# A change to a kernel

A Trainium2 kernel in raw Bass for eight cores. Each change is traced through the code before it is run; then its result is given, and at the end why.

## The inputs

From the reference program:

~~~python
D_MODEL = 1024
BATCH = 1
SEQ = 128
DEPTH = 1
DEC_BATCH = 1
DEC_SEQ = 1024
PAST_LEN = 128
GRID_W = 64
N_ATT_HEADS = 8
ATT_HEAD_DIM = 64
ATT_WIDTH = N_ATT_HEADS * ATT_HEAD_DIM
WIN_ROWS = 8
WIN_COLS = 16
N_ML_HEADS = 4
ML_HEAD_DIM = 128
ML_WIDTH = N_ML_HEADS * ML_HEAD_DIM
MIX_WIDTH = ATT_WIDTH + ML_WIDTH
N_GATES = 4 * N_ML_HEADS
PROJ_WIDTH = 3 * ATT_WIDTH + 4 * ML_WIDTH + N_GATES
ML_CHUNK = 64
D_FF = 2816
CONV_WIDTH = 3
ROPE_THETA = 10000.0
Q_BLOCK = 128
EPS = 1e-6
kernel_name = 'hybrid_natten_mlstm_prefix_dit_step'
_drawn_inputs = setup_inputs
def setup_inputs(seed: int = 0) -> dict:
    key = jax.random.key(seed)
    ks = jax.random.split(key, 26)
    f32 = jnp.float32
    def nrm(k, shape, s=1.0):
        return jax.random.normal(k, shape, f32) * s
    L = DEPTH
    i_bias = nrm(ks[0], (L, 2, 1, N_ML_HEADS), 0.1)
    f_bias = jnp.linspace(3.0, 6.0, N_ML_HEADS, dtype=f32) + nrm(ks[1], (L, 2, 1, N_ML_HEADS), 0.1)
    b_gate = jnp.concatenate([i_bias, f_bias], axis=2).reshape(L, N_GATES)
    return {
        'x_prompt': nrm(ks[2], (BATCH, SEQ, D_MODEL)),
        'x_sample': nrm(ks[3], (DEC_BATCH, DEC_SEQ, D_MODEL)),
        'cache_k': nrm(ks[4], (DEC_BATCH, L, PAST_LEN, N_ATT_HEADS, ATT_HEAD_DIM)),
        'cache_v': nrm(ks[5], (DEC_BATCH, L, PAST_LEN, N_ATT_HEADS, ATT_HEAD_DIM)),
        'state_C': nrm(ks[6], (DEC_BATCH, L, 2, N_ML_HEADS, ML_HEAD_DIM, ML_HEAD_DIM), 0.1),
        'state_n': nrm(ks[7], (DEC_BATCH, L, 2, N_ML_HEADS, ML_HEAD_DIM), 0.1),
        'state_m': nrm(ks[8], (DEC_BATCH, L, 2, N_ML_HEADS), 0.5),
        'c': nrm(ks[9], (DEC_BATCH, D_MODEL)),
        'c_ctx': nrm(ks[10], (D_MODEL,)),
        'w_mod': nrm(ks[11], (L, D_MODEL, 6 * D_MODEL), 0.5 * D_MODEL ** -0.5),
        'b_mod': nrm(ks[12], (L, 6 * D_MODEL), 0.02),
        'norm1_g': 1.0 + nrm(ks[13], (L, D_MODEL), 0.02),
        'norm2_g': 1.0 + nrm(ks[14], (L, D_MODEL), 0.02),
        'w_in': nrm(ks[15], (L, D_MODEL, PROJ_WIDTH), D_MODEL ** -0.5),
        'b_gate': b_gate,
        'q_norm_g': 1.0 + nrm(ks[16], (L, ATT_HEAD_DIM), 0.02),
        'k_norm_g': 1.0 + nrm(ks[17], (L, ATT_HEAD_DIM), 0.02),
        'rpb': nrm(ks[18], (L, N_ATT_HEADS, 2 * WIN_ROWS - 1, 2 * WIN_COLS - 1), 0.1),
        'ml_norm_g': 1.0 + nrm(ks[19], (L, ML_WIDTH), 0.02),
        'w_out': nrm(ks[20], (L, MIX_WIDTH, D_MODEL), MIX_WIDTH ** -0.5),
        'w_up': nrm(ks[21], (L, D_MODEL, 2 * D_FF), D_MODEL ** -0.5),
        'conv_w': nrm(ks[22], (L, CONV_WIDTH, 2 * D_FF), CONV_WIDTH ** -0.5),
        'conv_b': nrm(ks[23], (L, 2 * D_FF), 0.02),
        'w_down': nrm(ks[24], (L, D_FF, D_MODEL), D_FF ** -0.5),
    }
def setup_inputs(seed=0):
    import zlib
    import numpy as np
    out = dict(_drawn_inputs(seed))
    spreads = {}
    factors = {'cache_k': 4.542,
     'cache_v': 3.4,
     'state_C': 8.0,
     'state_n': 8.0,
     'state_m': 8.0,
     'norm2_g': 8.0,
     'q_norm_g': 8.0,
     'k_norm_g': 8.203,
     'rpb': 49.611,
     'ml_norm_g': 25.117,
     'conv_b': 8.0}
    for name, (base, spread) in spreads.items():
        noise = np.random.default_rng([zlib.crc32(name.encode()), seed]).standard_normal(out[name].shape)
        drawn = base * np.exp(spread * noise) if base else spread * noise
        out[name] = __import__('jax').numpy.asarray(drawn.astype(out[name].dtype))
    for name, factor in factors.items():
        out[name] = (out[name] * factor).astype(out[name].dtype)
    return out
~~~

## The kernel

This version passes the check below. Parts that the changes do not touch are left out, as marked.

~~~python
from contextlib import ExitStack
import concourse.bass as bass
from concourse import mybir
F32 = mybir.dt.float32
F32R = mybir.dt.float32r
ALU = mybir.AluOpType
ACT = mybir.ActivationFunctionType
AX = mybir.AxisListType
CORES = 8
P = 128
D = 1024
KT = D // P
# ... lines 13 to 27 left out
BLK = 512
# ... lines 29 to 32 left out
NEAR = 5 * P
TOK = 8 * P
TT = TOK // P
NT = NEAR // P
# ... lines 37 to 50 left out
S, S_MIX, S_END = 10, 10, 14
R, R_END, R_START = 12, 26, 12
WHOLE = (KT - 2, KT - 1)
def stream_order():
    out, at = [], [0]
    def mod(*blocks):
        out.extend(("m", b, k) for k in range(KT) for b in blocks)
# ... lines 58 to 87 left out
    slot, before, last = [], [], {}
# ... lines 89 to 227 left out
def keep_busy(pe, out, ones, n):
    for j in range(n):
        pe.matmul(out, ones, ones, start=True, stop=True)
# ... lines 231 to 237 left out
MATS = {}
# ... lines 239 to 241 left out
def project(nc, io, keep, w, right):
    with ExitStack() as ctx, ExitStack() as far:
# ... lines 244 to 257 left out
        keep["kT"] = kT = right.enter_context(nc.sbuf_tensor("keysT", [P, HP, KEYS], F32, side="right"))
        keep["v_at"] = v_at = right.enter_context(nc.sbuf_tensor("values", [P, AT, AW], F32, side="right"))
# ... lines 260 to 281 left out
        ak_sum = sb("pj_ak_sum", [P, NT, AH])
# ... lines 283 to 289 left out
        spare = ps("pj_spare", BLK)
# ... lines 291 to 309 left out
        mod_read = sem("pj_mod_read")
# ... lines 311 to 324 left out
        kv_done = sem("pj_kv_done")
        kv_read = sem("pj_kv_read")
        k_rope = sem("pj_k_rope")
        own_read = sem("pj_own_read")
        own_sum = sem("pj_own_sum")
        swap_done = sem("pj_swap_done")
        ak_done = sem("pj_ak_done")
        ak_squared = sem("pj_ak_squared")
        ak_summed = sem("pj_ak_summed")
        ak_rstd = sem("pj_ak_rstd")
        ak_scaled = sem("pj_ak_scaled")
        ak_turned = sem("pj_ak_turned")
        ak_read = sem("pj_ak_read")
        rms_in = sem("pj_rms_in")
        rms_sum = sem("pj_rms_sum")
        rms_rstd = sem("pj_rms_rstd")
        av_done = sem("pj_av_done")
        av_read = sem("pj_av_read")
        context_in = sem("pj_context_in")
        vec_link = sem("pj_vec_link")
        act_link = sem("pj_act_link")
        pool_link = sem("pj_pool_link")
        block = ctx.enter_context(nc.Block())
        SMALL = 16 * 6
        KV_BANKS = 5
        ones, ident = keep["ones"], mats[:, MATS["ident"]]
        def near_or_far(k, t):
            if t < NT:
                return [h_near[:, k, part, t * P:(t + 1) * P] for part in range(2)]
            return [h_far[:, k, part, t * P - NEAR:(t + 1) * P - NEAR] for part in range(2)]
        @block.sync
        def _(sp):
            def load_x(j, tokens, done):
                sp.dma_start(xT[:, 2 * j:2 * j + 2, tokens], io["xT"][:, 2 * j:2 * j + 2, tokens]).then_inc(done[j], 16)
            for j in range(4):
                load_x(j, slice(0, NEAR), near_in)
            w.load(sp, PLACE["m", 4, 0])
            for j in range(4):
                load_x(j, slice(NEAR, TOK), far_in)
            w.load(sp, PLACE["m", 10, 0] + R)
        @block.gpsimd
        def _(pool):
            link = Links(pool, pool_link)
            w.pool(pool, range(GATE_N + KT))
            pool.wait_ge(w.released, IN_AT[MK] + KT)
            pool.dma_start(kT[:, :, NEAR:], io["cache_kT"]).then_inc(context_in, 16)
            pool.dma_start(v_at[:, NT, :], io["cache_v"]).then_inc(context_in, 16)
            for t in range(NT):
                pool.wait_ge(ak_summed, t + 1)
                link.wait(pool.tensor_scalar(ak_sum[:, t, :], ak_sum[:, t, :], 1.0 / AD, EPS, ALU.mult, ALU.add))
                pool.tensor_tensor(ak_sum[:, t, :], ak_sum[:, t, :], half[:, :], ALU.pow).then_inc(ak_rstd, 1)
            pool.wait_ge(context_in, 32)
        def wait_kv(eng, b, t):
            if t == TT - 1:
                eng.wait_ge(w.released, IN_AT[b] + KT)
            else:
                eng.wait_ge(kv_done, (TT - 1) * (b - MV) + t + 1)
        def mod_out(blocks):
            at = slice(4 * blocks[0], 4 * blocks[-1] + 4)
            return (spare if blocks[0] < 8 else two)[:, at], at
        def mod_row_bank(b):
            return unit[0][0:1, :]
        def kv_bank(n):
            return (unit[0][:, :], unit[1][:, :], unit[2][:, :], two[:, 0:BLK], two[:, BLK:])[n % KV_BANKS]
        def own_banks(b):
            a = [rows[:, 0:BLK], rows[:, BLK:], unit[0][:, :], spare[:, :]] if b == MO else [two[:, 0:BLK], two[:, BLK:], unit[1][:, :], unit[2][:, :]]
            return [x[:, 0:2 * OWN] for x in a]
        def rms_cuts():
            n = 2 * OWN
            return [(slice(0, n), unit[0][:, 0:n]), (slice(n, 2 * n), spare[:, 0:n])]
        def token_bank(t):
            return (rows[:, 0:BLK], rows[:, BLK:], two[:, BLK:])[t % 3]
        def wait_tile(eng, b, t, done):
            if t == NT - 1:
                eng.wait_ge(w.released, IN_AT[b] + KT)
            else:
                eng.wait_ge(done, t + 1)
        @block.tensor
        def _(pe):
            def mod_slices(b, ks):
# ... lines 405 to 413 stand in the diff
                    if b not in MOD_ON_TENSOR:
                        pe.wait_ge(w.mod_used, (mod_turn(b) + 1) * KT)
                    row = b in MOD_ON_TENSOR
                    for j in range(4):
                        at = slice(j * P, (j + 1) * P)
                        part = mod_row_at[:, at] if row else acc[mod_turn(b) % 2][:, at]
                        mm = pe.matmul(mod_out((b,))[0][:, j:j + 1], part, ones[0:1 if row else P, 0:1], start=True, stop=True)
                    mm.then_inc(cols_done, 1)
            pe.wait_ge(ones_set, 1)
            pe.wait_ge(silu_c, 1)
            for j in range(KT // 2):
                pe.wait_ge(added, j + 1)
                for at in (slice(0, BLK), slice(BLK, NEAR)):
                    mm = pe.matmul(two[:, at], ones[:, :], sq_sum[j % 2][:, at], start=(j == 0), stop=(j == KT // 2 - 1))
                mm.then_inc(summed, 1)
            mod_slices(1, range(KT))
            mod_columns(0, 1)
            def gate_product(out, tokens, k, h, first, last):
                i = k // 4
                at = slice(k % 4 * P, k % 4 * P + P)
                return three(pe, out, w.parts(i, at), (h[:, k, 0, tokens], h[:, k, 1, tokens]), first, last)
            def gates_near(ks):
                for k in ks:
                    if k % 4 == 0:
                        w.wait_low(pe, k // 4)
                    pe.wait_ge(h_lo_near, k + 1)
                    gate_product(rows[:, 0:BLK], slice(0, BLK), k, h_near, k == 0, k == KT - 1)
                    gate_product(rows[:, BLK:NEAR], slice(BLK, NEAR), k, h_near, k == 0, False)
            def gates_far():
                for k in range(KT):
                    pe.wait_ge(h_lo_far, k + 1)
                    mm = gate_product(rows[:, NEAR:TOK], slice(0, FAR), k, h_far, False, k == KT - 1)
                    if k % 4 == 3:
                        mm.then_inc(w.released, 1)
            def sum_far():
                pe.wait_ge(far_added, KT - 1)
                pe.wait_ge(mod_read, 4)
                pe.matmul(spare[:, P:P + FAR], ones[:, :], far_sum, start=True, stop=True).then_inc(far_summed, 1)
            def token_tile(b, t, bank, last, ks=range(KT)):
                for k in ks:
                    if t == 0:
                        w.wait_low(pe, IN_AT[b] + k)
                    mm = three(pe, bank, near_or_far(k, t), w.parts(IN_AT[b] + k), k == 0, k == KT - 1)
                    if last:
                        mm.then_inc(w.released, 1)
                return mm
            def kv_block(b, first=0, between=lambda t: None):
                for t in range(first, TT):
                    n = TT * (b - MV) + t
                    if n >= KV_BANKS:
                        pe.wait_ge(kv_read, n - KV_BANKS + 1)
                    mm = token_tile(b, t, kv_bank(n), t == TT - 1)
                    if t < TT - 1:
                        mm.then_inc(kv_done, 1)
                    between(t)
            def own_block(b):
                for k in range(KT):
                    w.wait_low(pe, IN_AT[b] + k)
                    for c, bank in enumerate(own_banks(b)):
                        at = slice(c * P, c * P + P)
                        mm = pair(pe, bank, w.parts(IN_AT[b] + k, at), h_near[:, k, :, 0:OWN], k == 0, k == KT - 1)
                    mm.then_inc(w.released, 1)
            def rms_sums():
                pe.wait_ge(rms_in, 1)
                for at, bank in rms_cuts():
                    mm = pe.matmul(bank, mats[:, MATS["pairs"]], rms_sq[:, at], start=True, stop=True)
                mm.then_inc(rms_sum, 1)
            def ak_turn(t):
                pe.wait_ge(ak_scaled, t + 1)
                if t >= 2:
                    pe.wait_ge(ak_read, t - 1)
                for hp in range(HP):
                    mm = pe.transpose(unit[1 + t % 2][:, hp * P:(hp + 1) * P], ak_norm[t % 2][:, hp * P:(hp + 1) * P], ident)
                mm.then_inc(ak_turned, 1)
# ... lines 488 to 499 stand in the diff
                    mm = token_tile(MV, t, kv_bank(t), False, [k])
                    if k == KT - 1:
                        mm.then_inc(kv_done, 1)
                if k == KT // 2 + 1:
                    sum_far()
                gates_near([k])
            gates_far()
            kv_block(MV, KV_BANKS)
            def turn_weights():
                pe.wait_ge(weigh, 1)
                pe.wait_ge(own_rows, 1)
                for t in range(1, TT):
                    pe.transpose(rows[:, (t - 1) * RW:t * RW], run[:, t * P:(t + 1) * P], ident[0:RW, 0:RW])
                for t in range(2):
                    mm = pe.transpose(rows[:, (TT - 1 + t) * RW:(TT + t) * RW], nat[:, 0, t * P:(t + 1) * P], ident[0:RW, 0:RW])
                mm.then_inc(turned, 1)
            def beside_keys(t):
                for b, at in ((4, 1), (5, 4), (6, 5), (7, TT - 1)):
                    if t == at:
                        mod_columns(b)
                if t == 3:
                    turn_weights()
            kv_block(MK, 0, beside_keys)
            pe.wait_ge(kv_read, 2 * TT - 1)
            own_block(MQ)
            pe.wait_ge(kv_read, 2 * TT)
            pe.wait_ge(turned_read, 1)
            pe.wait_ge(mod_read, 8)
            own_block(MO)
            pe.wait_ge(own_sum, 4)
            own_block(AQ)
            pe.wait_ge(own_sum, 8)
            def wait_bank(n):
                if n == 2:
                    pe.wait_ge(own_sum, 12)
                elif n >= 3:
                    pe.wait_ge(*((ak_scaled, n - 2) if n - 3 < NT else (av_read, n - 2 - NT)))
            for t in range(NT):
                wait_bank(t)
                mm = token_tile(AK, t, token_bank(t), t == NT - 1)
                if t < NT - 1:
                    mm.then_inc(ak_done, 1)
                if t == 0:
                    for at, bank in rms_cuts():
                        mm = pe.matmul(bank, mats[:, MATS["swap"]], keep["q_ml"][:, :, :].rearrange("p h n -> p (h n)")[:, at], start=True, stop=True)
                    mm.then_inc(swap_done, 1)
                if t == 2:
                    rms_sums()
                if t >= 2:
                    ak_turn(t - 2)
            for t in range(NT):
                wait_bank(NT + t)
                mm = token_tile(AV, t, token_bank(NT + t), t == NT - 1)
                if t < NT - 1:
                    mm.then_inc(av_done, 1)
                if t < 2:
# ... lines 556 to 562 stand in the diff
            link = Links(act, act_link)
            act.dma_start(cols[:, :], io["cols"]).then_inc(cols_in, 16)
            act.wait_ge(cols_in, 16)
            act.activation(csilu[:, :], cols[:, COLS["c"]], ACT.Silu).then_inc(silu_c, 1)
            for k in range(KT):
                act.wait_ge(near_in[k // 2], 16)
                if k >= 2:
                    act.wait_ge(added, k // 2)
                act.activation(sq[k % 2], xT[:, k, 0:NEAR], ACT.Square).then_inc(squared, 1)
            act.wait_ge(summed, KT // 2)
            link.wait(act.activation(rstd[:, 0:NEAR], two[:, 0:NEAR], ACT.Ln, scale=1.0 / D, bias=keep["eps"][:, 0:1]))
            act.activation(rstd[:, 0:NEAR], rstd[:, 0:NEAR], ACT.Exp, scale=-0.5).then_inc(rstd_done, 1)
            act.wait_ge(w.mod_taken, KT)
            act.activation(mod_row_at, mod_row_bank(1), ACT.Copy).then_inc(mod_row, 1)
            def set_h(k, tokens, hi, hi_done, done):
                at = dict(scale=gain[:, k:k + 1], bias=modc[:, mod_at(SH1, k):mod_at(SH1, k) + 1])
                act.activation(hi[:, k, 0, :], xT[:, k, tokens], ACT.Identity, **at).then_inc(hi_done, 1)
                act.wait_ge(hi_done, k + 1)
                act.activation(xT[:, k, tokens], xT[:, k, tokens], ACT.Identity, **at).then_inc(done, 1)
            def near(k):
                act.wait_ge(scaled, k + 1)
                act.wait_ge(gained, k // (KT // 2) + 1)
                set_h(k, slice(0, NEAR), h_near, h_hi, h_set)
            def square_far(k):
                act.wait_ge(far_in[k // 2], 16)
                if k >= FAR_RING:
                    act.wait_ge(far_added, max(k - FAR_RING, 1))
                act.activation(far_sq[k % FAR_RING], xT[:, k, NEAR:], ACT.Square).then_inc(far_squared, 1)
            w.act(act, range(3))
            near(0)
            w.act(act, range(3, 5))
            near(1)
            w.act(act, [5])
            near(2)
            near(3)
            for to, name in ((mats[:, :], "mats"), (cos[:, :, :, :], "cos"), (sin[:, :, :, :], "sin"), (keep["pick"][:, :, :], "pick")):
                act.dma_start(to, io[name]).then_inc(small_in, 16)
            w.act(act, range(GATE_N + KT // 2, GATE_N + KT))
            for k in range(FAR_RING):
                square_far(k)
            near(4)
            near(5)
            square_far(4)
            square_far(5)
            near(6)
            square_far(6)
            square_far(7)
            near(7)
            act.wait_ge(far_summed, 1)
            link.wait(act.activation(rstd[:, NEAR:], spare[:, P:P + FAR], ACT.Ln, scale=1.0 / D, bias=keep["eps"][:, 0:1]))
            act.activation(rstd[:, NEAR:], rstd[:, NEAR:], ACT.Exp, scale=-0.5).then_inc(far_rstd, 1)
            for k in range(KT):
                act.wait_ge(far_scaled, k + 1)
                set_h(k, slice(NEAR, TOK), h_far, far_hi, far_shifted)
            for to, name in ((li, "mask_i"), (lf, "mask_f")):
                act.dma_start(to, io[name]).then_inc(small_in, 16)
            def take_v(t):
                n = t
                wait_kv(act, MV, t)
                act.wait_ge(ones_set, 2)
                act.activation(v_ml[:, t, :, 0:MD], kv_bank(n).rearrange("p (h n) -> p h n", h=MH), ACT.Copy).then_inc(kv_read, 1)
            def take_k(t):
                n = TT + t
                wait_kv(act, MK, t)
                if t >= 2:
                    act.wait_ge(k_rope, t - 1)
                act.activation(k_raw[t % 2], kv_bank(n), ACT.Copy, scale=MD ** -0.5).then_inc(kv_read, 1)
            take_v(0)
            take_v(1)
            act.wait_ge(soft_in, 1)
            link.wait(act.activation(row_tmp, row_tmp, ACT.Exp, scale=-1.0))
            act.activation(row_tmp, row_tmp, ACT.Ln, bias=1.0).then_inc(soft_out, 1)
            take_v(2)
            take_v(3)
            for t in range(4, TT - 1):
                take_v(t)
            w.act(act, block_of(MK))
            take_v(TT - 1)
            act.wait_ge(state_m, 1)
            act.activation(run[:, OWN:], li[:, OWN:], ACT.Exp, bias=tiny[:, 3:4]).then_inc(weigh, 1)
# ... lines 643 to 676 left out
            def take_av(t):
                wait_tile(act, AV, t, av_done)
                act.activation(v_at[:, t, :], token_bank(NT + t), ACT.Copy).then_inc(av_read, 1)
# ... lines 680 to 693 left out
            for t in range(NT):
                take_av(t)
                if t < 2:
                    take_ak(NT - 2 + t)
        @block.vector
        def _(dve):
# ... lines 700 to 702 left out
            dve.memset(ones[:, :], 1.0).then_inc(ones_set, 1)
# ... lines 704 to 723 left out
            def mod_take(*blocks):
                dve.wait_ge(cols_done, blocks[-1] + 1)
                bank, at = mod_out(blocks)
                dve.tensor_tensor(modc[:, at], bank, cols[:, COLS["b_mod"]][:, at], ALU.add).then_inc(mod_read, len(blocks))
# ... lines 728 to 743 left out
            def gain_of(part):
                mod_take(2 * part, 2 * part + 1)
                dve.wait_ge(mod_read, 2 * part + 2)
# ... lines 747 to 912 left out
def mix(nc, io, keep, w):
    with ExitStack() as ctx:
# ... lines 915 to 918 left out
        cols, mats, ones, pick = keep["cols"], keep["mats"], keep["ones"], keep["pick"]
# ... lines 920 to 963 left out
        both = sem("mx_both")
# ... lines 965 to 1026 left out
        def _(pe):
# ... lines 1028 to 1044 left out
            def read_out(n):
# ... lines 1046 to 1052 left out
                for part, (v, c) in enumerate((([v_ml[:, t, h, 0:MD] for t in range(2)], state[:, r, h, 0:MD]), ([ones[:, :]] * 2, n_rep[n % 2][:, :]))):
# ... lines 1054 to 1098 left out
            def head_sums(c):
# ... lines 1100 to 1102 left out
                pe.matmul(one[3][:, 0:2 * OWN], ones[:, :], hsq[:, 2 * c:2 * c + 2, :].rearrange("p h n -> p (h n)"), start=True, stop=True).then_inc(h_sum, 1)
# ... lines 1104 to 1117 left out
            for n in range(UNITS + 3):
# ... lines 1119 to 1124 left out
                if n >= UNITS:
                    keep_busy(pe, big[0][:, 0:P], ones[:, :], 4)
# ... lines 1127 to 1130 left out
            keep_busy(pe, big[0][:, 0:P], ones[:, :], 10)
        @block.scalar
        def _(act):
# ... lines 1134 to 1142 left out
            def spread_n(n):
# ... lines 1144 to 1146 left out
                act.activation(n_rep[n % 2][:, :], ones[:, :], ACT.Identity, scale=state[:, n % 2, n // 2, MD:HD]).then_inc(n_done, 1)
# ... lines 1148 to 1290 left out
def finish(nc, io, keep, w):
    with w.more, ExitStack() as ctx:
# ... lines 1293 to 1366 left out
        def _(pe):
# ... lines 1368 to 1392 left out
            for k in range(KT):
                pe.wait_ge(squared, k + 1)
                mm = pe.matmul(banks[0][:, 0, 0:OWN], keep["ones"][:, :], sq[:, k, :], start=(k == 0), stop=(k == KT - 1))
            mm.then_inc(summed, 1)
            for j in range(KT):
                mm = pe.matmul(banks[1][:, 0, j:j + 1], keep["mod_acc"][j // 4][:, j % 4 * P:(j % 4 + 1) * P], keep["ones"][:, 0:1], start=True, stop=True)
            mm.then_inc(g2_out, 1)
            keep_busy(pe, banks[1][:, 1, 0:P], keep["ones"][:, :], 9)
# ... lines 1401 to 1489 left out
        def _(dve):
# ... lines 1491 to 1501 left out
            def gated_by_columns(out, acc, gate, done, x, cols_done, end, beside=lambda k: None):
                for c in range(4):
                    dve.wait_ge(*((cols_done, c + 1) if c < 3 else (w.released, end)))
                    gated(out, [4 + c], acc, gate, done, x)
                    beside(4 + c)
# ... lines 1507 to 1594 left out
    before, after = np.arange(a - 1, -1, -1), np.arange(e, LAT)
    nb, na = a - lo, hi - e
    return np.concatenate([np.arange(a, e), before[:nb], after[:na], before[nb:], after[na:]])
def core_constants(core):
# ... lines 1599 to 1601 left out
    cos, sin = np.ones((TOK, 2, 32), f), np.zeros((TOK, 2, 32), f)
# ... lines 1603 to 1622 left out
    pairs = np.kron(np.eye(2, dtype=f), np.ones((AD, AD), f))
# ... lines 1624 to 1685 left out
    for core in range(CORES):
# ... lines 1687 to 1702 left out
def program(nc, io):
    with ExitStack() as ctx, ExitStack() as right:
        keep = {}
        def keeping(name, shape, dt=F32, to=ctx):
            keep[name] = to.enter_context(nc.sbuf_tensor("keep_" + name, shape, dt))
        w = Weights(nc, ctx, io)
        keeping("cols", [P, N_COLS])
        keeping("ones", [P, P])
# ... lines 1711 to 1751 left out
~~~

## The check

Each version is built for the chip and then run in the instruction-level simulator with its race detector on. The run must end, and the outputs must be finite and agree with the reference within bounds. A version can fail by a data race, a semaphore race, a deadlock, NaN or inf, wrong values, a read of memory that it has not written, or a refusal by the build. The simulator fills memory that was never written with NaN and refuses most reads of bytes that still belong to an earlier tile.

## Change 1, to the kernel above

~~~diff
--- before.py
+++ after.py
@@ -405,9 +405,9 @@
                 for k in ks:
                     raw = w.wait_raw(pe, ("m", b, k))
                     pe.matmul(mod_row_bank(b), csilu[:, k:k + 1], raw, start=(k == 0), stop=(k == KT - 1)).then_inc(w.mod_taken, 1)
-            def mod_columns(*blocks):
+            def mod_columns(*blocks, beside=0):
                 if blocks[0]:
-                    pe.wait_ge(mod_read, blocks[0])
+                    pe.wait_ge(mod_read, blocks[0] - beside)
                 if blocks[-1] in MOD_ON_TENSOR:
                     pe.wait_ge(mod_row, mod_turn(blocks[-1]) + 1)
                 for b in blocks:
@@ -488,12 +488,16 @@
             first, rest = range(KT // 2), range(KT // 2, KT)
             for k in first:
                 pe.wait_ge(h_lo_near, k + 1)
+                if k == KT // 2 - 1:
+                    mod_columns(2)
                 for t in range(KV_BANKS):
                     token_tile(MV, t, kv_bank(t), False, [k])
                 if k < 2:
                     gates_near([k])
-            mod_columns(2, 3)
-            gates_near([2, 3])
+            gates_near([2])
+            mod_columns(3, beside=1)
+            gates_near([3])
+            keep_busy(pe, spare[:, P:2 * P], ones[:, :], 12)
             for k in rest:
                 pe.wait_ge(h_lo_near, k + 1)
                 for t in range(KV_BANKS):
@@ -556,7 +560,7 @@
                     ak_turn(NT - 2 + t)
                 if t == 1:
                     mod_columns(8)
-                if t == NT - 1:
+                if t == NT - 2:
                     mod_columns(9)
         @block.scalar
         def _(act):
~~~

### Trace

1. Hunks in order.
 - Hunk 1 gives `mod_columns` a `beside` argument that lowers its `mod_read` wait.
 - Hunk 2 splits `mod_columns(2, 3)`. Block 2 goes before the k = 3 token tiles, and block 3 goes between `gates_near([2])` and `gates_near([3])` with `beside=1`. It also adds `keep_busy(pe, spare[:, P:2 * P], ones[:, :], 12)`. Touched: PSUM `spare`, `rows`, the five kv banks; semaphores `mod_read`, `cols_done`, `h_lo_near`.
 - Hunk 3 moves `mod_columns(9)` from t = 4 to t = 3 of the AV loop (NT = 5). Touched: `two`, `cols_done`, `mod_read`.

2. Can the lowered wait hang or overwrite? `mod_columns(2)` waits `mod_read` >= 2, which `gain_of(0)` gives through `mod_take(0, 1)` (increment 2). `mod_columns(3, beside=1)` also waits 3 - 1 = 2. Vector takes the two together: `gain_of(1)` calls `mod_take(2, 3)`, which waits `cols_done` >= 4 and then raises `mod_read` to 4. A wait of 3 would never be met in this order, and `beside=1` avoids that. Other calls keep `beside=0`, so their values stay.

3. Do the split column writes meet Vector's read of `spare`? Block 2 fills columns 8 to 11 and `cols_done` becomes 3; block 3 fills 12 to 15 and it becomes 4. The printed read of `bank[:, 8:16]` starts only after `cols_done` >= 4, the increment on the last matmul of block 3. The earlier read of columns 0 to 7 is closed by `mod_read` >= 2. These column writes are ordered.

4. Does the early placement of block 2 hang? It waits, unless on the tensor path, for `w.mod_used`. The Tensor instructions now behind it are the k = 3 `token_tile(..., False, [k])` calls, which release nothing and increment `kv_done` only at k = 7. For block 3, only `gates_near([3])` moved behind it, also without an increment. No producer can have lost a signal by the move.

5. Does interleaving disturb the open accumulations? At k = 3 the five kv groups in `unit[0..2]` and both halves of `two` are open, and gate groups are open in `rows`. The `start=True` of the column matmuls acts on `spare`. The Trainium skill's page on PSUM limits the clearing to the bank and quadrants written, so the open sums in other banks survive. The gate order remains 0, 1, 2, 3.

6. Now the new `keep_busy`. It runs `pe.matmul(out, ones, ones, start=True, stop=True)` twelve times on columns 128 to 255 of `spare`. `ones` is [128, 128] F32, already used as stationary and moving operand elsewhere; it is set before `ones_set` >= 1. The region lies inside the 512 columns of `spare`. Legal operands, initialised data.

7. What orders these twelve writes against Vector's use of `spare`? `spare` is `ps("pj_spare", BLK)`: 512 fp32 words, 2 KiB per partition, exactly one bank. Columns 8 to 15, which Vector reads, and columns 128 to 255, which Tensor writes, share it on all four quadrants. Vector's read is `dve.tensor_tensor(modc[:, at], bank, ...)`, begun after `cols_done` reaches 4, and its end is signalled by `mod_read` reaching 4.

8. Tensor's sequence after that `cols_done` increment is `gates_near([3])`, then `keep_busy`. In `gates_near([3])` k % 4 is 3, so `wait_low` is skipped; the only wait is `h_lo_near` >= 4. Could that wait imply that `mod_take(2, 3)` has finished? No: the same value 4 was already required at the head of the k = 3 trip, before `mod_columns(2)` and hence before `cols_done` could be 4. It therefore precedes the read and tells nothing about its end.

9. Is there an order through Scalar? `near(4)` waits `gained` >= 4 // 4 + 1 = 2, the second half of the gain, so `h_lo_near` = 5 would follow `gain_of(1)`. But Tensor waits for 5 only in `for k in rest`, after `keep_busy`. `sum_far` waits `mod_read` >= 4 before writing the same columns of `spare`, but it comes at k = 5. Nothing between the block 3 increment and the twelve matmuls waits on `mod_read` beyond 2.

10. Does having disjoint columns help? The Trainium skill's PSUM page says a Tensor write and a Vector read of one bank and quadrant at the same time raise a collision even at disjoint columns, and that the hardware does not stall. The guard must be by bank. In time, `gates_near([3])` runs two triple products over 512 and 128 columns first; if Vector takes its turn promptly, its short 8-column read may end beforehand. That is a gap in time, not an order: Vector also does other work there, and its queue position is in lines left out. The pair stays unordered.

11. After `keep_busy`, does the stale content matter? `sum_far` writes `spare[:, P:P + FAR]` with `start=True`, FAR = 1024 - 640 = 384, overwriting columns 128 to 511 before Scalar reads them. Columns 8 to 15 keep their data. No wrong value arises on a schedule without a collision.

12. Hunk 3: `mod_columns(9)` at t = 3 waits `mod_read` >= 9, from the taking of block 8, whose columns are written at t = 1. Blocks 8 and 9 use columns 32 to 39 of the first half of `two`, while `token_bank` uses `rows` and the second half, so the banks differ. `own_sum` >= 12 closed the AQ reads of `two`. What moved behind the wait is the t = 4 tile with eight `released` increments. Whether block 9's slices depend on those increments rests on the left-out stream order and load lines; the printed lines show no such cycle.

13. Weighing: the waits and column writes of the split hold, and hunk 3 shows no printed fault. The unguarded `keep_busy` on `spare`'s bank beside Vector's read of blocks 2 and 3 is the one concrete fault: neither a semaphore nor a queue orders the two engines. The forecast is a data race in the form of a PSUM bank conflict; the remaining chance lies in the time gap hiding the overlap from the detector.

Verdict before the run: it fails with a data race (chance of passing: 24 in 100).

### Result

The version failed with a data race.

~~~text
PsumBankConflict: PSUM bank conflict (core 0): DVE READ(pj_spare) and the earlier PE WRITE(pj_spare) both use PSUM bank 7, partitions 0-31, and nothing orders them: the earlier instruction is PE instruction #123 and engine DVE is only synchronized with PE instructions through #110.
Prior Instruction I-454 :  PE Matmult out=[dt.float32@pj_spare_set+128:[[512, 128], [1, 128]]] in=[dt.float32@keep_ones_set:[[128, 128], [1, 128]], dt.float32@keep_ones_set:[[128, 128], [1, 128]]] start_tensor_calc=True stop_tensor_calc=True tile_size=(128, 128) tile_position=(0, 0) 
Current Instruction I-1976 : DVE TensorTensor out=[dt.float32@keep_mod_set+8:[[48, 128], [1, 8]]] in=[dt.float32@pj_spare_set+8:[[512, 128], [1, 8]], dt.float32@keep_cols_set+16:[[258, 128], [1, 8]]] op=AluOpType.add  update:S[pj_mod_read]+=2
~~~

## Trying a fix

Steps 7 to 10 found this: PE #123 (I-454) is a `keep_busy` matmul on `spare`, bank 7, and I-1976 is the block 2 and 3 read, with DVE ordered only through PE #110. `pe.wait_ge(mod_read, 4)` before `keep_busy` supplies the missing end of that read.

~~~diff
--- before.py
+++ after.py
@@ -498,4 +498,5 @@
             mod_columns(3, beside=1)
             gates_near([3])
+            pe.wait_ge(mod_read, 4)
             keep_busy(pe, spare[:, P:2 * P], ones[:, :], 12)
             for k in rest:
~~~

I-1976 raises `mod_read` to 4, so its read ends before the twelve matmuls begin. The wait adds no cycle: the k = 4 trip needs `h_lo_near` >= 5, which already follows `gain_of(1)`, and `keep_busy` signals nothing. The remaining risk is a hidden fault at the earlier `mod_columns(9)`, whose `mod_read` >= 9 and `w.mod_used` waits rest on left-out lines. That risk is moderate, so a pass is likely. Chance of passing: 85 in 100.

The patched version passed the check.

The pass confirms that the added wait orders the twelve matmuls behind Vector's read without a deadlock; the patched version was not run on a chip. The patch cures the fault and keeps all three hunks, giving up the overlap of `keep_busy` with that read. That the k = 4 trip already follows `gain_of(1)` rests on left-out lines. No run tested the move of `mod_columns(9)` alone.

## Why change 1 failed

The deciding rule is in the Trainium skill's page on PSUM: two engines on one bank and quadrant must be ordered, even at disjoint columns. Before the change the next write to this bank, `sum_far`, came after `pe.wait_ge(mod_read, 4)`. The same page says an actual overlap raises a hardware error and colliding reads mostly return wrong data, so a run on a chip could return wrong values; it was not run there.

The trace in hindsight. Steps 7 to 10 decided it, and they hold. Step 4 is false in one detail: `gates_near([3])` did not move behind block 3, since it already stood behind `mod_columns(2, 3)`. What moved is `gates_near([2])`, to ahead of block 3, and it makes no increment, so the conclusion of the step stands. Step 9 rested partly on left-out lines for who raises `gained`. Step 10 left open whether the time gap hides the overlap, and the message settles that the detector reports the missing order. Step 12 left the stream order behind `mod_columns(9)` open; the patched version keeps that move, so the simulator met no cycle there.

To carry over. When filler matmuls are added into a PSUM tile, find every other engine's access to that bank in the quadrants that the matmuls write, whatever the columns, and check that each is ordered against them: either the matmuls wait for the end of that access, or the access waits for the end of the matmuls. A wait already met before the access was released orders nothing.
